# A change to a kernel

A Trainium2 kernel in raw Bass. Each change is traced through the code before it is run; then its result is given, and at the end why.

## The inputs

From the reference program:

~~~python
D_MODEL = 1024
BATCH = 1
SEQ = 256
DEPTH = 2
DEC_BATCH = 8
DEC_SEQ = 4
PAST_LEN = 2048
PAGE_SIZE = 128
D_MIX = D_MODEL
GROUP_W = D_MIX // 4
H_A = 4
HD_A = GROUP_W // H_A
CONV_W = 4
LRU_C = 8.0
H_B = 4
DK_B = GROUP_W // H_B
DV_B = GROUP_W // H_B
H_C = 4
DK_C = GROUP_W // H_C
DV_C = GROUP_W // H_C
H_D = 4
DK_D = GROUP_W // H_D
DV_D = GROUP_W // H_D
CHUNK = 64
ROPE_BASE = 10000.0
D_FF = 2816
N_EXPERTS = 8
TOP_K = 2
D_FF_EXPERT = 1408
N_DENSE = (DEPTH + 1) // 2
N_MOE = DEPTH // 2
ALPHA = (2.0 * DEPTH) ** 0.25
BETA = (8.0 * DEPTH) ** -0.25
LN_EPS = 1e-5
HEAD_EPS = 1e-6
NEG_BIG = -1e30
LB_FLOOR = 1e-30
PROJ_SIZES = (GROUP_W, GROUP_W,
              H_B * DK_B, H_B * DK_B, H_B * DV_B, H_B * DV_B, H_B, H_B,
              H_C * DK_C, H_C * DK_C, H_C * DV_C, H_C * DV_C,
              H_D * DK_D, H_D * DK_D, H_D * DV_D, H_D * DV_D)
D_IN = sum(PROJ_SIZES)
kernel_name = 'hybrid_rglru_mlstm_retnet_hgrn2_decode_step'
~~~

The reference program's inputs, by name, type and shape:

~~~text
x_prompt: float32 [1, 256, 1024]
x_sample: float32 [8, 4, 1024]
state_rglru_h: float32 [2, 8, 256]
state_rglru_conv: float32 [2, 8, 3, 256]
state_mlstm_C: float32 [2, 8, 4, 64, 64]
state_mlstm_n: float32 [2, 8, 4, 64]
state_mlstm_m: float32 [2, 8, 4]
state_ret_S: float32 [2, 8, 4, 64, 64]
state_hgrn_S: float32 [2, 8, 4, 64, 64]
w_in: float32 [2, 1024, 3592]
w_out: float32 [2, 1024, 1024]
ln_mix_g: float32 [2, 1024]
ln_mix_b: float32 [2, 1024]
ln_ffn_g: float32 [2, 1024]
ln_ffn_b: float32 [2, 1024]
conv_w: float32 [2, 4, 256]
conv_b: float32 [2, 256]
lru_wr: float32 [2, 4, 64, 64]
lru_br: float32 [2, 256]
lru_wi: float32 [2, 4, 64, 64]
lru_bi: float32 [2, 256]
lru_lambda: float32 [2, 256]
mlstm_bi: float32 [2, 4]
mlstm_bf: float32 [2, 4]
mlstm_norm_g: float32 [2, 256]
ret_norm_g: float32 [2, 256]
hgrn_lb: float32 [2, 256]
hgrn_norm_g: float32 [2, 256]
ffn_w1: float32 [1, 1024, 2816]
ffn_w3: float32 [1, 1024, 2816]
ffn_w2: float32 [1, 2816, 1024]
moe_router: float32 [1, 1024, 8]
moe_router_b: float32 [1, 8]
moe_w1: float32 [1, 8, 1024, 1408]
moe_w3: float32 [1, 8, 1024, 1408]
moe_w2: float32 [1, 8, 1408, 1024]
~~~

## The kernel

This version passes the check below. Parts that the changes do not touch are left out, as marked.

~~~python
from contextlib import ExitStack
import numpy as np
import concourse.bass as bass
from concourse import mybir
F32 = mybir.dt.float32
U32 = mybir.dt.uint32
ALU = mybir.AluOpType
ACT = mybir.ActivationFunctionType
AX_X = mybir.AxisListType.X
P = 128
D, KT = 1024, 8
SEQ, NB, DSEQ = 256, 8, 4
NS = NB * DSEQ
T = SEQ + NS
DEPTH, GW, NH, HD = 2, 256, 4, 64
PAST = 2048
D_FF, NE, D_FE = 2816, 8, 1408
# ... lines 18 to 38 left out
SEVEN_GROUPS = ((0, 2), (2, 5), (5, 7))
CAP, NG, GT = 96, 3, 32
HALVES = slice(0, P), slice(P, T)
TH = T // 2
TOKEN_HALVES = slice(0, TH), slice(TH, T)
LN_HALVES = TOKEN_HALVES, HALVES, HALVES[::-1]
ROWS_ORDER = (1, 0, 2)
NUP, KH, KD = 11, KT // 2, 11
HALF_OUT, HALF_DOWN = 6, 5
# ... lines 48 to 54 stand in the diff
W1_AT = (0, 1, 9, 10, 11, 12, 13, 14)
W3_AT = (2, 3, 4, 15, 5, 6, 7, 8)
STORES = 3 * 2 + 2
HR = P // NH
VEC = {}
for _name, _rows in (("ln_mix_g", 16), ("ln_mix_b", 16), ("ln_ffn_g", 16), ("ln_ffn_b", 16), ("conv_w", 16),
                     ("conv_b", 4), ("lru_br", 4), ("lru_bi", 4), ("lru_lambda", 4), ("mlstm_norm_g", 4),
                     ("ret_norm_g", 4), ("hgrn_norm_g", 4), ("hgrn_lb", 4)):
# ... lines 63 to 75 left out
x_sum ln_mean_ps ln_sq ln_fold ln_var_ps ln_xc ln_sd ln_xn z_xc dve_chain
y_stored lgp_ps lgp_done logits_ps first_xe xtk_ps xtk_done flag_ready lg_ready xg_zeroed small_zeroed sel_done pos_ps count_ps places_done oh_ready oh_ps
idx_ready gate_exp x_sent xgt_in_0 xgt_in_1 xe_done d_x d_x_ps u1_step u3_step u3_last ht_done dn_step
moe_s moe_h y_ev y_last y_sent gh_ready gh_ps gt_ready comb_ps base_ready sample_in z_total zs_ps glo_in_0 glo_in_1 glo_in_2 ln_room dl_step ghi_in_0 ghi_in_1 ghi_in_2 ln_rows_in z_sq z_sd y_rows gate_row d_up
# ... lines 80 to 115 left out
def shape_tables():
    parts, where, at = [], {}, 0
    def put(name, a):
        nonlocal at
# ... lines 120 to 123 left out
        where[name] = (at, a.shape[0], a.shape[1:])
        parts.append(flat)
        at += flat.shape[1]
# ... lines 127 to 130 left out
    put("slot0", np.ones((P, 1)) * (CAP * np.arange(NE))[None])
# ... lines 132 to 135 left out
    half = HD // 2
    put("room", np.zeros((P, P)))
    pos = np.concatenate([np.arange(SEQ), PAST + np.tile(np.arange(DSEQ), NB)]).astype(np.float32)
    inv = (np.float32(10000.0) ** (-np.arange(half, dtype=np.float32) / np.float32(half))).astype(np.float32)
    ang = (pos[None, :] * inv[:, None]).astype(np.float32)
    rows = r % HD % half
    put("cos", np.cos(ang.astype(np.float64))[rows])
    put("sin", np.sin(ang.astype(np.float64))[rows] * np.where(r % HD < half, -1.0, 1.0)[:, None])
# ... lines 144 to 175 left out
    put("slots", np.ones((P, 1)) * np.arange(CAP)[None])
    put("tokmean", (r[:, None] % GT == r[None] % GT) / D)
    return np.ascontiguousarray(np.concatenate(parts, 1)), where
def decoder_kernel(nc, A, out, tab, where):
    with ExitStack() as ctx:
        def sb(name, shape):
            return ctx.enter_context(nc.sbuf_tensor(name, shape, F32))
        S = {n: ctx.enter_context(nc.semaphore(n)) for n in SEMAPHORES}
# ... lines 184 to 214 left out
        w2_last = [ctx.enter_context(nc.semaphore(f"w2_last_{j}")) for j in range(NCH)]
        w2_full = [ctx.enter_context(nc.semaphore(f"w2_full_{j}")) for j in range(NCH)]
        UP = sb("up_slots", [P, 11, 2048])
        OV = sb("overlay", [P, 11264])
        TB = sb("tables", [P, tab.shape[1]])
# ... lines 220 to 222 left out
        MB = sb("mix_or_moe", [P, 8588])
# ... lines 224 to 226 left out
        SM = sb("small", [P, 600])
        LC = sb("layer_consts", [P, 16])
        PS = ctx.enter_context(nc.psum_tensor("ps", [P, 8, 512], F32))
        def tb(name):
            at, rows, shape = where[name]
            n = int(np.prod(shape))
            a = TB[0:rows, at:at + n]
            if len(shape) == 2:
                a = a.rearrange("p (a b) -> p a b", a=shape[0])
            return a
        def cut(buf, at, *shape):
            a = buf[:, at:at + int(np.prod(shape))]
            if len(shape) == 2:
                a = a.rearrange("p (a b) -> p a b", a=shape[0])
            if len(shape) == 3:
                a = a.rearrange("p (a b c) -> p a b c", a=shape[0], b=shape[1])
            if len(shape) == 4:
                a = a.rearrange("p (a b c d) -> p a b c d", a=shape[0], b=shape[1], c=shape[2])
            return a
        VE, STC, GB, M0, RW, RB = (CO_[:, at:at + n] for at, n in COLS.values())
# ... lines 247 to 249 left out
        ident = tb("ident")
        onesc = tb("ones")
# ... lines 252 to 255 left out
        SQS = [cut(OV, at * T, KT, T) for at in (0, NPT, 0)]
        XS, RSTD, SDEV = (cut(OV, at * T, 1, T)[:, 0] for at in (25, 26, 27))
# ... lines 258 to 262 left out
        VT = cut(MB, 0, 3, 6 * P + NH)
        KTK = cut(MB, 2316, 2, 3, 2 * P)
        S0 = cut(MB, 3852, 3, 2 * NB * HD)
        WT = cut(MB, 6924, NH, WS)
        VALUES_AT = ((0, HD + 1), (NH * (HD + 1), HD), (NH * (HD + 1) + 2 * P, HD))
        UPF = UP[:, :, :].rearrange("p a b -> p (a b)")
# ... lines 269 to 273 left out
        W2ALL = cut(OV, 0, FT, D)
        W2 = [W2ALL[:, i] for i in range(FT)]
        W2_PARTS = ((0, 3), (3, 6), (6, 9), (9, FT))
        XE = [cut(MB, 768 * i, KT, CAP) for i in range(2)]
        XGT = [cut(MB, 1536 + 768 * i, NG, D // NCH) for i in range(2)]
        HID = [cut(MB, 3584 + NG * CH * i, NG, CH) for i in range(2)]
        free_tb, late_tb = where["before"][0], where["gatesel"][0]
        XTK = cut(TB, free_tb + NG * CO, 3, D)
        YB = cut(TB, free_tb, NG, CO)
        HT = cut(TB, free_tb + 3 * D + NG * CO, NG, FT, GT)
        GLO, GHI = cut(OV, 0, 3, D), cut(OV, 3 * D, 3, D)
# ... lines 285 to 293 stand in the diff
        sil_d = cut(TB, free_tb + NG * CO + 3 * D, 2, T)
        YE = cut(TB, free_tb + NG * CO, KT, T)
        GROW = TB[0:NE, free_tb + NG * CO + 3 * D + 2 * T:free_tb + NG * CO + 3 * D + 3 * T]
        vec = {name: VE[:, at:at + n] for name, (at, n) in VEC.items()}
        def slot(s):
            return UP[:, s, :].rearrange("p (k n) -> p k n", k=8)
        TU = cut(OV, NPT * T, 4, KH, TH)
        UPSUM = [[cut(UPF, 8 * 2048 + 3072 * h + 1024 * i, 2, KH, P) for i in range(3)] for h in range(2)]
        UPB = [UP[:, s:s + 2, :].rearrange("p j (k n) -> p j k n", n=256) for s, _ in UP_SLOTS]
# ... lines 303 to 305 left out
        TD = [cut(MB, 0, KD, TH), cut(MB, KD * TH, KD, TH), None, cut(MB, 6924, KD, TH)]
        T3D = [cut(MB, 2 * KD * TH, 2, TH), cut(MB, 2 * KD * TH + 2 * TH, 2, TH)]
# ... lines 308 to 312 left out
        BLOCKS = [[cut(UPF, at + 512 * j, KH, P) for j in range(7)] for at in SEVEN_AT]
        SEVEN_OUT = [cut(UPF, at, n, TH) for at, n in ((6 * 2048 + 9530, 2), (3584, 3), (6 * 2048 + 9818, 2))]
# ... lines 315 to 328 left out
        rotmp = cut(MB, 6924, 2, T), cut(MB, 6924 + 576, 2, T)
# ... lines 330 to 349 left out
        CHOICE, ROW = (SM[:, at:at + 6].rearrange("p (n t) -> p n t", n=2) for at in (216, 222))
        E2, G1, G2, FIRST, GDIF, GLOW, GHIGH = (SM[:, 228 + 3 * i:231 + 3 * i] for i in range(7))
        ZSUM, ZMEAN, ZSQ, ZSD, HIGH, GEARLY, HLAST = (SM[:, 249 + 3 * i:252 + 3 * i] for i in range(7))
# ... lines 353 to 355 left out
        XG = nc.dram_tensor("expert_tokens", (NE * CAP, D), F32, kind="Internal").ap()
        YG = nc.dram_tensor("expert_rows", (NE * CAP, D), F32, kind="Internal").ap()
# ... lines 358 to 366 left out
        def values_of(kind, rows, t):
            at, step = VALUES_AT[kind]
            return VT[rows, t, at:at + NH * step].rearrange("p (h v) -> p h v", v=step)[:, :, 0:HD]
# ... lines 370 to 372 left out
        def _(sp):
            def x_half_in(i):
                k = slice(4 * i, 4 * i + 4)
# ... lines 376 to 380 left out
            def down_in(m):
                for j, s in enumerate(DOWN_SLOTS[m % 2]):
# ... lines 383 to 470 left out
            def last_down_weights():
                rows = w2[NE - 1].rearrange("(p i) d -> p i d", i=FT)
                wide = UPF[:, 9 * D_FE:9 * D_FE + 8 * D].rearrange("p (i d) -> p i d", d=D)
                pair = UPF[:, 0:2 * D].rearrange("p (i d) -> p i d", d=D)
# ... lines 475 to 480 left out
                sp.dma_start(pair, rows[:, 9:FT, :]).then_inc(w2_last[3], 16)
                sp.wait_ge(S["dn_step"], FT * (NE - 1))
                sp.dma_start(W2ALL[:, 7:8, :], rows[:, 8:9, :]).then_inc(w2_last[2], 16)
            def down_weights(e):
                rows = w2[e].rearrange("(p i) d -> p i d", i=FT)
                for j, (i, end) in enumerate(W2_PARTS):
                    sp.wait_ge(S["dn_step"], FT * (e - 1) + end)
# ... lines 488 to 491 left out
            def first_down_part(j):
                i, end = W2_PARTS[j]
                sp.dma_start(W2ALL[:, i:end, :], w2[0].rearrange("(p i) d -> p i d", i=FT)[:, i:end, :]).then_inc(w2_full[j], 16)
# ... lines 495 to 521 left out
            for c in range(NCH):
                sp.dma_start(ZLAST[GT * c:GT * c + GT, :], XTK[0:NS, 2, CO * c:CO * c + CO]).then_inc(S["sample_in"], 16)
# ... lines 524 to 529 left out
            for c in range(NCH):
                sp.dma_start(ys[:, CO * c:CO * c + CO], ZLAST[GT * c:GT * c + GT, :]).then_inc(S["y_stored"], 16)
            sp.wait_ge(S["y_stored"], 16 * (2 + NCH))
        @block.gpsimd
        def _(pool):
# ... lines 535 to 551 left out
            for l in range(DEPTH):
# ... lines 553 to 566 left out
                def values(vm, kind):
                    pool.tensor_tensor(
                        vm.rearrange("p (b v) -> p b v", b=NB), SAMPLE_VALUES[kind].unsqueeze(1).to_broadcast([P, NB, HD]),
                        tb("batchmask").unsqueeze(2).to_broadcast([P, NB, HD]), ALU.mult).then_inc(S["vm_ready"], 1)
                pool.wait_ge(*mark("ml_ac", "vt", l))
                values(VM_ML, 0)
                if l == 0:
                    for e in range(NE):
                        pool.dma_start(XG[CAP * e:CAP * e + CAP, :], tab[0:CAP, 0:D]).then_inc(S["xg_zeroed"], 16)
# ... lines 576 to 607 left out
            def expert_tokens(e):
                src = XG[CAP * e:CAP * e + CAP, :].rearrange("(g t) (q n) -> q t g n", g=NG, q=NCH)
                for q in range(NCH):
                    pool.dma_start(XGT[e % 2][GT * q:GT * q + GT], src[q]).then_inc(S[f"xgt_in_{e % 2}"], 16)
# ... lines 612 to 617 left out
            for i, name in enumerate(("ln_ffn_g", "ln_ffn_b")):
                pool.dma_start(LNROWS[:, i], A[name][1:2, :].to_broadcast([P, D])).then_inc(S["ln_rows_in"], 16)
# ... lines 620 to 633 left out
        def _(pe):
            def mm(o, lhsT, rhs, start=True, stop=True):
                return pe.matmul(o, lhsT, rhs, start=start, stop=stop)
            def tr(o, src, k):
                return pe.transpose(o, src, ident[0:k, 0:k])
# ... lines 639 to 641 left out
            def mean(q, h, evicted, count):
# ... lines 643 to 649 left out
                mm(PS[:, 6, c], tb("lnmean"), X[:, 7, c], False, True).then_inc(S["ln_mean_ps"], 1)
# ... lines 651 to 665 left out
            def mix(l):
# ... lines 667 to 681 left out
                def proj_tile(i, *cols):
                    cols = cols or (slice(0, T),)
# ... lines 684 to 694 left out
                def seven(q, start, end):
# ... lines 696 to 699 left out
                    for j in range(start, end):
                        g = 0 if j < 2 else 1 if j < 5 else 2
                        at = j - SEVEN_GROUPS[g][0]
# ... lines 703 to 843 left out
                def value(kind):
                    at, step = VALUES_AT[kind]
# ... lines 846 to 903 left out
                if l == 0:
# ... lines 905 to 909 left out
                    for h, sem in enumerate((S["first_panel_in"], full[0])):
# ... lines 911 to 1095 left out
            for l in range(DEPTH):
# ... lines 1097 to 1106 left out
                for part in ((0, 1, 6, 7, 4, 5), (2, 3)):
                    for b in range(2):
                        for n, k in enumerate(part):
                            if b == 0 and n % 2 == 0:
                                pe.wait_ge(S["mixed"], 4 * l + (n // 2 + 1 if len(part) > 2 else 4))
# ... lines 1112 to 1290 left out
            def x_rows(t, i):
                n = P if t < 2 else NS
                for k in range(4 * i, 4 * i + 4):
                    last = tr(PS[0:n, 2 + 2 * t + i, (k % 4) * P:(k % 4) * P + P], X[:, k, t * P:t * P + n], P)
# ... lines 1295 to 1299 left out
            for k in range(KT):
                if k % 4 == 0:
                    pe.wait_ge(S["ln_sq"], 4 * 2 + 2 + k // 4 + 1)
                last = mm(PS[:, 7, c], tb("lnmean"), SQS[2][:, k, c], k == 0, k == KT - 1)
# ... lines 1304 to 1320 left out
            for t in range(3):
                n = P if t < 2 else NS
                last = mm(PS[0:n, 0, t * NE:t * NE + NE], LGP[:, t * P:t * P + n], tb("groupsum"))
# ... lines 1324 to 1331 left out
            mm(PS[:, 0, 0:3 * NE], tb("before"), sel, True, False)
# ... lines 1333 to 1339 left out
            def first_tokens():
                pe.wait_ge(S["xtk_done"], 6)
                for g in range(NG):
                    for t in range(3):
# ... lines 1344 to 1346 left out
                        for q in range(NCH):
                            last = mm(PS[GT * q:GT * q + GT, 5 + g, 0:CO], OH[0:n, t, GT * g:GT * g + GT],
                                      XTK[0:n, t, CO * q:CO * q + CO], t == 0, t == 2)
                    last.then_inc(S["oh_ps"], 1)
            def up_product(e, k, w, g, bank):
                for j in range(NCH):
                    last = mm(PS[GT * j:GT * j + GT, bank, 0:CH], XE[e % 2][:, k, GT * g:GT * g + GT],
                              w[k][:, CH * j:CH * j + CH], k == 0, k == KT - 1)
                return last
            def up_step(e, k, w, sem, step, banks):
                if k % 2 == 0:
                    pe.wait_ge(sem[k // 2], 16 * (e + 1))
                for g in range(NG):
                    if e == 1 and step is S["u1_step"] and k == 0 and g == 2:
                        pe.wait_ge(S["moe_h"], 1)
# ... lines 1362 to 1374 left out
            def w2_part(e, j):
                return (w2_full[j], 16 * (e + 1)) if e < NE - 1 else (w2_last[j], 32 if j == 2 else 16)
            def down(e, first_bank):
                pe.wait_ge(S["ht_done"], NG * (e + 1))
                for i in range(FT):
                    if i % 3 == 0:
                        pe.wait_ge(*w2_part(e, i // 3))
                    for g in range(NG):
                        for c in range(NCH):
                            last = mm(PS[GT * c:GT * c + GT, first_bank + g, 0:CO], HT[:, g, i],
                                      W2[i][:, CO * c:CO * c + CO], i == 0, i == FT - 1)
                    last.then_inc(S["dn_step"], 1)
            def last_slots():
# ... lines 1388 to 1396 stand in the diff
                    for k in range(KT):
                        if g == 0 and k % 2 == 0:
                            pe.wait_ge(w3_full[k // 2], 16 * NE)
                        for j in range(NCH):
# ... lines 1401 to 1434 stand in the diff
            def sample_sums():
                for i, col in enumerate((ZSUM, ZSQ)):
                    pe.wait_ge(S["z_total"], i + 1)
                    mm(PS[:, 7, CO + i:CO + i + 1], tb("tokmean"), col[:, 2:3]).then_inc(S["zs_ps"], 1)
            with pe.If(sparse):
                pe.sem_inc(S["ln_room"], 1)
                first_up()
                for e in range(NE):
                    a, b = (0, 3) if e % 2 == 0 else (3, 0)
                    if e:
                        pe.wait_ge(S["xe_done"], e + 1)
                        if e >= 2:
                            pe.wait_ge(S["moe_h"], NG * e)
# ... lines 1448 to 1456 left out
                    for k in range(KT):
                        if k == 0 and e == 1:
                            pe.wait_ge(S["moe_h"], NG)
                        if k == 0 and e >= 2:
                            pe.wait_ge(S["y_ev"], NG * (e - 1))
                        up_step(e, k, W3, w3_full, S["u3_step"], range(b, b + NG))
                    if e:
                        pe.wait_ge(S["moe_s"], NG * (e + 1))
# ... lines 1465 to 1472 stand in the diff
                for t in range(3):
                    n = P if t < 2 else NS
                    last = tr(PS[0:NE, 0, t * P:t * P + n], GTOK[0:n, t], n)
                last.then_inc(S["d_gate_ps"], 1)
                pe.sem_inc(S["first_xe"], 1)
                pe.sem_inc(S["xe_done"], 1)
                for e in range(1, NE):
                    pe.wait_ge(S[f"xgt_in_{e % 2}"], 64 * ((e + 1) // 2))
                    pe.sem_inc(S["xe_done"], 1)
                pe.wait_ge(S["xtk_done"], 6)
                for t in range(3):
                    n = P if t < 2 else NS
                    for k in range(KT):
                        last = tr(PS[:, 1 + 2 * t + k // 4, (k % 4) * P:(k % 4) * P + n], XTK[0:n, t, k::KT], n)
                last.then_inc(S["d_x_ps"], 1)
                pe.wait_ge(S["d_x"], 1)
                for e in range(NE):
                    if e:
                        pe.wait_ge(S["moe_h"], FT * e)
                    mm(PS[:, 0, 0:T], ident[0:NE, e:e + 1].to_broadcast([NE, P]), GROW).then_inc(S["d_gate_ps"], 1)
# ... lines 1493 to 1495 left out
                    for i in range(FT):
                        if i >= 2:
                            pe.wait_ge(S["moe_h"], FT * e + i - 1)
                        for half, w in enumerate((W1, W3)):
                            for k in range(KT):
                                last = mm(PS[:, 1 + 2 * (i % 2) + half, 0:T], w[k][:, i::FT], X[:, k],
                                          k == 0, k == KT - 1)
                        last.then_inc(S["d_up"], 1)
                    pe.wait_ge(S["d_up"], FT * e + FT)
                    pe.sem_inc(S["u1_step"], KT)
                    pe.sem_inc(S["u3_step"], KT)
                    pe.wait_ge(S["moe_h"], FT * e + FT)
                    for j in range(NCH):
                        pe.wait_ge(*w2_part(e, j))
                    w2 = W2LAST if e == NE - 1 else W2
                    for m in range(KT):
                        if m >= 2 or e:
                            pe.wait_ge(S["d_ye"], 1 + KT * e + max(m - 1, 0))
                        for i in range(FT):
                            last = mm(PS[:, 5 + m % 2, 0:T], w2[i][:, m * P:m * P + P], hid_d[:, i], i == 0, i == FT - 1)
                        last.then_inc(S["d_dn"], 1)
                    pe.wait_ge(S["d_dn"], KT * e + KT)
                    pe.sem_inc(S["dn_step"], FT)
                pe.wait_ge(S["d_ye"], 1 + KT * NE)
                for t in range(3):
                    n = P if t < 2 else NS
                    for k in range(KT):
                        last = tr(PS[0:n, 2 * t + k // 4, (k % 4) * P:(k % 4) * P + P], YE[:, k, t * P:t * P + n], P)
# ... lines 1524 to 1527 left out
        def _(act):
            def f(o, i, fn, **kw):
                return act.activation(o, i, fn, **kw)
# ... lines 1531 to 1554 left out
            def mix(l):
# ... lines 1556 to 1559 left out
                def tile(i):
                    n = ORDER[i // 2] + i % 2
                    act.wait_ge(S["in_ps"], N_IN * l + dense(i) + 1)
                    f(proj[:, n], PS[:, 3 if l and i == 2 else i % 2, 0:T], ACT.Copy).then_inc(S["in_ev"], 1)
                def seven(q, g):
# ... lines 1565 to 1568 left out
                    f(SEVEN_OUT[g], PS[:, (3 * q + g) % 2, 0:n * TH].rearrange("p (n t) -> p n t", n=n), ACT.Copy
# ... lines 1570 to 1583 left out
                def values(bank, kind, name):
                    need(name.replace("_ac", "_ps"), "vt")
                    at, step = VALUES_AT[kind]
                    dst = VT[:, 0:2, at:at + NH * step].rearrange("p t (h v) -> p t h v", v=step)[:, :, :, 0:HD]
                    f(dst, PS[:, bank, :].rearrange("p (t h v) -> p t h v", t=2, h=NH), ACT.Copy)
                    f(values_of(kind, slice(0, NS), 2), PS[0:NS, bank + 1, 0:256].rearrange("p (h v) -> p h v", h=NH), ACT.Copy)
                    end(f(SAMPLE_VALUES[kind], PS[:, bank + 1, 256:256 + HD], ACT.Copy), name, "vt")
# ... lines 1591 to 1707 left out
            def up_s1(n):
# ... lines 1709 to 1711 left out
                ffn_done(f(S1B[n % 2], PS[:, 2 * (n % 2):2 * (n % 2) + 2, 0:TH], ACT.Copy), "ffn_ac", "s1", n)
            def x_rows(t):
                n = P if t < 2 else NS
                for i in range(2):
                    act.wait_ge(S["xtk_ps"], 2 * ROWS_ORDER.index(t) + i + 1)
                    f(XTK[0:n, t, 512 * i:512 * i + 512], PS[0:n, 2 + 2 * t + i, :], ACT.Copy
                      ).then_inc(S["xtk_done"], 1)
            for l in range(DEPTH):
# ... lines 1720 to 1737 left out
                if l == 0:
                    def up_s5(n):
# ... lines 1740 to 1742 left out
                        ffn_done(f(S5B, PS[:, 6:8, 0:TH], ACT.Copy), "ffn_ac", "s5", n)
# ... lines 1744 to 1778 left out
            def last_norm():
                for t in range(2):
                    act.wait_ge(S["z_xc"], t + 1)
                    f(GHI[:, t], XTK[:, t], ACT.Square, bias=ZMEAN[:, t:t + 1], accum_out=ZSQ[:, t:t + 1]).then_inc(S["z_sq"], 1)
                    act.wait_ge(S["z_sq"], t + 1)
                    f(ZSD[:, t:t + 1], ZSQ[:, t:t + 1], ACT.Sqrt, scale=1.0 / D, bias=LN_EPS).then_inc(S["z_sd"], 1)
                act.wait_ge(S["z_xc"], 3)
                f(GHI[:, 2, 0:CO], ZLAST, ACT.Square, bias=ZMEAN[:, 2:3], accum_out=ZSQ[:, 2:3]).then_inc(S["z_total"], 1)
                act.wait_ge(S["zs_ps"], 2)
                f(ZSD[:, 2:3], PS[:, 7, CO + 1:CO + 2], ACT.Sqrt, bias=LN_EPS).then_inc(S["z_sd"], 1)
            with act.If(sparse):
# ... lines 1790 to 1793 left out
                def rows_out(e):
                    act.wait_ge(S["dn_step"], FT * (e + 1))
                    if e:
                        act.wait_ge(S["y_sent"], 64 * e)
                    for g in range(NG):
                        f(YB[:, g], PS[:, (0 if e == NE - 2 else 3 * ((e + 1) % 2)) + g, 0:CO], ACT.Copy).then_inc(S["y_ev"], 1)
                    act.wait_ge(S["y_ev"], NG * (e + 1))
                    dst = YG[CAP * e:CAP * e + CAP, :].rearrange("(g t) (c n) -> c t g n", g=NG, c=NCH)
                    for c in range(NCH):
                        act.dma_start(dst[c], YB[GT * c:GT * c + GT, :, :]).then_inc(S["y_sent"], 16)
                silu(0)
                for e in range(1, NE):
# ... lines 1806 to 1814 stand in the diff
                    for i in range(FT):
                        act.wait_ge(S["d_up"], FT * e + i + 1)
                        if e or i >= 2:
                            act.wait_ge(S["moe_h"], FT * e + max(i - 1, 0))
                        f(sil_d[:, i % 2], PS[:, 1 + 2 * (i % 2), 0:T], ACT.Silu).then_inc(S["moe_s"], 1)
                act.wait_ge(S["d_ye"], 1 + KT * NE)
                act.sem_inc(S["y_sent"], 64 * (NE - 1))
                last_norm()
        @block.vector
        def _(v):
            chain = [0]
            def link(ins):
                chain[0] += 1
                ins.then_inc(S["dve_chain"], 1)
                v.wait_ge(S["dve_chain"], chain[0])
# ... lines 1830 to 1832 left out
            tt, ts, stt, cp = v.tensor_tensor, v.tensor_scalar, v.scalar_tensor_tensor, v.tensor_copy
# ... lines 1834 to 1840 left out
            link(stt(t0, lam, -1.0, lam, M, MX))
# ... lines 1842 to 1867 left out
            def decay_const():
                link(tt(pl, pl, z, M))
                link(ts(t0, lam, -1.0, 0.0, M, MX))
                link(stt(t0, pl, 2.0, t0, M, AD))
# ... lines 1872 to 1875 left out
            def residual(m, c, bank, evicted):
                x2 = X[:, 2 * m:2 * m + 2, c]
                stt(x2, x2, ALPHA, PS[:, bank:bank + 2, c], M, AD).then_inc(evicted, 1)
# ... lines 1879 to 1889 left out
            def center(q, h):
# ... lines 1891 to 1893 left out
                for i in range(2):
                    x4 = X[:, 4 * i:4 * i + 4, c]
                    tt(x4, x4, PS[:, 6, c].unsqueeze(1).to_broadcast([P, 4, n]), SU).then_inc(S["ln_xc"], 1)
# ... lines 1897 to 1906 left out
            def scale_tiles(q, l, h, g, tiles):
                c = LN_HALVES[q][h]
                for k in tiles:
                    stt(X[:, k, c], X[:, k, c], vec[g][:, KT * l + k:KT * l + k + 1], RSTD[:, c], M, M
# ... lines 1911 to 1914 left out
            def mix(l):
# ... lines 1916 to 1924 left out
                def gate_bias():
# ... lines 1926 to 1928 left out
                    end(stt(rtmp, rlf, -1.0, rlf, M, MX), "gate_dv", "abs")
                def gate_rows():
                    need("gate_ac", "ln")
                    link(stt(rlf, rlf, 0.0, rtmp, MN, SU))
                    v.tensor_tensor_scan(rb, tb("keep256"), rlf, 0.0, M, AD)
                    link(cp(rtmp, rlf))
                    link(v.memset(rtmp[:, SEQ:T:DSEQ], NEG))
                    link(tt(N0S[:, 48:56], rlf[:, SEQ:T:DSEQ], M0[:, l, :], AD))
                    link(cp(rlf, rli))
                def gate_maxima():
                    link(tt(rlf[:, SEQ:T:DSEQ], rli[:, SEQ:T:DSEQ], N0S[:, 48:56], MX))
                    link(v.tensor_tensor_scan(rm, rtmp, rlf, 0.0, AD, MX))
                    cp(M1[:, 0:1], rm[:, SEQ - 1:SEQ])
                    cp(M1[:, 1:1 + NB], rm[:, SEQ + DSEQ - 1:T:DSEQ])
                    tt(rli, rli, rb, SU)
                    link(tt(rb, rb, rm, SU))
                    m0b = M0[:, l, :].unsqueeze(2).to_broadcast([P, NB, DSEQ])
                    tt(risc.rearrange(four, b=NB), rb[:, SEQ:T].rearrange(four, b=NB), m0b, AD)
                    ts(rtmp[:, 0:SEQ], rli[:, 0:SEQ], rb[:, SEQ - 1:SEQ], None, AD)
                    aend = rb[:, SEQ + DSEQ - 1:T:DSEQ].unsqueeze(2).to_broadcast([P, NB, DSEQ])
                    end(tt(rtmp[:, SEQ:T].rearrange(four, b=NB), rli[:, SEQ:T].rearrange(four, b=NB), aend, AD),
                        "gate_dv", "rows")
                def gate_cols():
                    need("gate_ps", "mcol")
                    cp(mcol[:, 0:2], PS[:, 6, 0:16].rearrange("p (t k h) -> p t k h", t=2, k=2))
                    cp(mcol[0:NS, 2, 0], PS[0:NS, 6, 16:20])
                    end_wait(cp(mcol[:, 2, 1, 0:1], PS[:, 6, 20:21]), "gate_dv", "mcol")
# ... lines 1956 to 2301 left out
                end_wait(cp(SC0[:, :, :], PS[:, 4, 0:P].rearrange("p (a v) -> p a v", a=2)), "hg_dv", "c0")
# ... lines 2303 to 2390 left out
            def hidden_sums(g):
                k, n = 2 * g, min(2, KD - 2 * g)
                pair = hid[:, 2 * k:2 * k + 2 * n].rearrange("p (a b) t -> p a b t", b=2)
# ... lines 2394 to 2402 left out
            for l in range(DEPTH):
# ... lines 2404 to 2431 left out
                else:
# ... lines 2433 to 2442 left out
                    cp(LGP[:, first], PS[:, 0, 0:first.stop - first.start]).then_inc(S["lgp_done"], 1)
                if l == 0:
# ... lines 2445 to 2497 left out
                    def down_panel(m, a, b, c):
# ... lines 2499 to 2512 left out
                        stt(top[:, 0:TH], top[:, 0:TH], ALPHA, PS[:, a, 0:TH], M, AD)
# ... lines 2514 to 2549 left out
            cp(LGP[:, second], PS[:, 1, 0:second.stop - second.start]).then_inc(S["lgp_done"], 1)
            v.wait_ge(S["logits_ps"], 1)
            tt(LG[:, 0:2], PS[:, 0, 0:2 * NE].rearrange("p (t e) -> p t e", t=2), RB[:, :].unsqueeze(1).to_broadcast([P, 2, NE]), AD)
# ... lines 2553 to 2559 left out
            iota = tb("iota8").unsqueeze(1).unsqueeze(1).to_broadcast([P, 2, 3, NE])
            link(cp(CHOICE, TOPI[:, :, 0:2].rearrange("p t n -> p n t")))
            link(tt(EQ, iota, CHOICE.unsqueeze(3).to_broadcast([P, 2, 3, NE]), ALU.is_equal))
# ... lines 2563 to 2565 left out
            slot0 = tb("slot0").unsqueeze(1).to_broadcast([P, 3, NE])
            stt(PB[:, 0:2], PS[:, 0, 0:16].rearrange("p (t e) -> p t e", t=2), CAP - 1.0, slot0[:, 0:2], MN, AD)
            stt(PB[0:NS, 2], PS[0:NS, 0, 16:24], CAP - 1.0, slot0[0:NS, 2], MN, AD).then_inc(S["places_done"], 1)
            v.wait_ge(S["places_done"], 1)
            for t in range(3):
                ts(OH[:, t], tb("slots"), PB[:, t, 0:1], SEL[:, t, 0:1], ALU.is_equal, M).then_inc(S["oh_ready"], 1)
            v.wait_ge(S["count_ps"], 1)
            link(v.tensor_reduce(ZSUM[0:1, 0:1], PS[0:1, 1, 0:NE], AX_X, MX))
            ts(FLAG[:, :], ZSUM[0:1, 0:1], float(CAP), None, ALU.is_le).then_inc(S["flag_ready"], 1)
            link(tt(PICK, EQ, PB.unsqueeze(1).to_broadcast([P, 2, 3, NE]), M))
# ... lines 2576 to 2578 left out
            def gate_values():
# ... lines 2580 to 2587 left out
                link(tt(GHIGH, G1, GDIF, SU))
                link(tt(HIGH, ROW[:, 0], ROW[:, 1], MX))
                ts(SLOT[:, 2], HIGH, CAP * (NE - 1) - 1.0, None, MN).then_inc(S["idx_ready"], 1)
                ts(HLAST, HIGH, CAP * (NE - 1.0), None, SU)
                link(ts(GEARLY, HIGH, CAP * (NE - 1) - 0.5, None, ALU.is_lt))
                link(tt(GEARLY, GEARLY, GHIGH, M))
            v.wait_ge(S["flag_ready"], 1)
            sparse = v.value_load(FLAG[0:1, 0:1], min_val=0, max_val=1)
            def last_norm():
                v.wait_ge(S["ln_rows_in"], 32 * (1 + NCH))
                for t in range(2):
                    v.wait_ge(S["z_sq"], t + 1)
                    link(stt(XTK[:, t], XTK[:, t], ZMEAN[:, t:t + 1], LNROWS[:, 0], AD, M))
                    if t == 0:
                        v.wait_ge(S["zs_ps"], 1)
                        sig(ts(ZMEAN[:, 2:3], PS[:, 7, CO:CO + 1], -1.0, None, M), S["z_xc"], 3)
                for t in range(2):
                    v.wait_ge(S["z_sd"], t + 1)
                    link(v.reciprocal(ZSD[:, t:t + 1], ZSD[:, t:t + 1]))
                    stt(XTK[:, t], XTK[:, t], ZSD[:, t:t + 1], LNROWS[:, 1], M, AD).then_inc(S["y_rows"], 1)
                v.wait_ge(S["z_total"], 2)
                link(stt(ZLAST, ZLAST, ZMEAN[:, 2:3], LNLAST[:, 0], AD, M))
                v.wait_ge(S["z_sd"], 3)
                link(v.reciprocal(ZSD[:, 2:3], ZSD[:, 2:3]))
                stt(ZLAST, ZLAST, ZSD[:, 2:3], LNLAST[:, 1], M, AD).then_inc(S["y_rows"], 1)
            before = chain[0]
            with v.If(sparse):
                def tokens(e):
# ... lines 2616 to 2618 left out
                    for g in range(NG):
                        last = v.transpose(XE[e % 2][:, :, GT * g:GT * g + GT],
                                           XGT[e % 2][:, g].rearrange("p (n k) -> p k n", k=KT))
                    last.then_inc(S["xe_done"], 1)
                def cols(e, g):
                    if e and g == 0:
                        v.wait_ge(S["dn_step"], FT * e)
                    v.wait_ge(S["moe_h"], NG * e + g + 1)
                    v.transpose(HT[:, g], HID[e % 2][:, g].rearrange("p (q i) -> p i q", i=FT)).then_inc(S["ht_done"], 1)
                def hidden(e):
                    if e < NE - 1:
                        v.wait_ge(S["u3_step"], KT * (e + 1))
                    for g in range(NG):
# ... lines 2632 to 2635 left out
                        tt(h, h, PS[:, (3 if e == NE - 1 else 3 * ((e + 1) % 2)) + g, 0:CH], M).then_inc(S["moe_h"], 1)
                        if e == NE - 1:
                            cols(e, g)
                for g in range(NG):
                    v.wait_ge(S["oh_ps"], g + 1)
                    v.transpose(XE[0][:, :, GT * g:GT * g + GT], PS[:, 5 + g, 0:CO].rearrange("p (n k) -> p k n", k=KT)
                                ).then_inc(S["first_xe" if g < 2 else "xe_done"], 1)
                gate_values()
                v.wait_ge(S["x_sent"], 96)
                link(ts(XTK, XTK, ALPHA, None, M))
                for e in range(NE):
                    if e:
                        for g in range(NG):
                            cols(e - 1, g)
# ... lines 2650 to 2668 stand in the diff
                    v.wait_ge(S[f"glo_in_{t}"], 16)
                    link(stt(XTK[0:n, t], GLO[0:n, t], GLOW[0:n, t:t + 1], XTK[0:n, t], M, AD))
                    v.wait_ge(S[f"ghi_in_{t}"], 16)
                    last = stt(XTK[0:n, t], GHI[0:n, t], GEARLY[0:n, t:t + 1], XTK[0:n, t], M, AD)
                    if t == 2:
                        last.then_inc(S["base_ready"], 1)
                link(last)
# ... lines 2676 to 2684 stand in the diff
                chain[0] = before
                gate_values()
                link(tt(GTOK, EQ[:, 0], G1.unsqueeze(2).to_broadcast([P, 3, NE]), M))
                link(tt(SEL, EQ[:, 1], G2.unsqueeze(2).to_broadcast([P, 3, NE]), M))
                tt(GTOK, GTOK, SEL, AD).then_inc(S["gate_row"], 1)
                v.wait_ge(S["d_gate_ps"], 1)
                v.wait_ge(S["x_sent"], 96)
                link(cp(GROW, PS[0:NE, 0, 0:T]))
# ... lines 2693 to 2695 left out
                for t in range(3):
                    n = P if t < 2 else NS
                    for i in range(2):
                        last = cp(X[:, 4 * i:4 * i + 4, t * P:t * P + n],
                                  PS[:, 1 + 2 * t + i, :].rearrange("p (k t) -> p k t", k=4)[:, :, 0:n])
                last.then_inc(S["d_x"], 1)
                for e in range(NE):
                    v.wait_ge(S["d_gate_ps"], e + 2)
                    for i in range(FT):
                        v.wait_ge(S["moe_s"], FT * e + i + 1)
                        h = sil_d[:, i % 2]
                        link(tt(h, h, PS[:, 2 + 2 * (i % 2), 0:T], M))
                        tt(hid_d[:, i], h, PS[:, 0, 0:T], M).then_inc(S["moe_h"], 1)
# ... lines 2709 to 2713 left out
                for t in range(3):
# ... lines 2715 to 2717 left out
                    for i in range(2):
                        last = cp(XTK[0:n, t, 512 * i:512 * i + 512], PS[0:n, 2 * t + i, :])
                    link(last)
                v.sem_inc(S["base_ready"], 1)
                for t in range(2):
                    link(v.tensor_reduce(ZSUM[:, t:t + 1], XTK[:, t], AX_X, AD))
                    sig(ts(ZMEAN[:, t:t + 1], ZSUM[:, t:t + 1], -1.0 / D, None, M), S["z_xc"], t + 1)
                v.wait_ge(S["sample_in"], 16 * NCH)
                v.tensor_reduce(ZSUM[:, 2:3], ZLAST, AX_X, AD).then_inc(S["z_total"], 1)
# ... lines 2727 to 2729 left out
def _panels(w, starts, width=256):
    l, d, _ = w.shape
    out = np.empty((l, len(starts), P, d // P * width), np.float32)
    for i, c in enumerate(starts):
        out[:, i] = w[:, :, c:c + width].reshape(l, d // P, P, width).transpose(0, 2, 1, 3).reshape(l, P, -1)
    return out
def _exchanged(w, axis, tiles):
    w = np.moveaxis(w.copy(), axis, 0)
    for at in tiles:
        w[at:at + P] = np.concatenate([w[at + HD:at + P], w[at:at + HD]], 0)
    return np.moveaxis(w, 0, axis)
def _arrays(a):
# ... lines 2742 to 2758 left out
    order = [blocks[:, :, :, half, :, out] for out, half in ((0, 0), (0, 1), (1, 1), (1, 0))]
# ... lines 2760 to 2768 left out
    for ri, n in enumerate(("lru_wr", "lru_wi")):
# ... lines 2770 to 2781 left out
def _results(r):
    c = r["columns"].transpose(0, 2, 1)
    def rows(at, shape):
        n = int(np.prod(shape[1:])) // P
        return np.ascontiguousarray(c[:, at:at + n].reshape(shape))
# ... lines 2787 to 2790 left out
    both = []
# ... lines 2792 to 2812 left out
~~~

## The check

Each version is built for the chip and then run in the instruction-level simulator with its race detector on. The run must end, and the outputs must be finite and agree with the reference within bounds. A version can fail by a data race, a semaphore race, a deadlock, NaN or inf, wrong values, a read of memory that it has not written, or a refusal by the build. The simulator fills memory that was never written with NaN and refuses most reads of bytes that still belong to an earlier tile.

## Change 1, to the kernel above

~~~diff
--- before.py
+++ after.py
@@ -48,7 +48,6 @@
 NCH = 4
 CH, CO = D_FE // NCH, D // NCH
 FT = D_FE // P
-SLOT_AT = (((6, 0), (7, 0), (6, T)), ((6, P), (7, P), (7, T)), ((6, SEQ), (7, SEQ), (6, T + P)))
 UP_SLOTS = [((0, 1), (6, 7), (2, 3))[n % 3] if n < 8 else ((0, 1), (6, 7))[n % 2] for n in range(NUP)]
 DOWN_SLOTS = ((2, 3, 4), (8, 9, 10))
 U1_BANKS = [(0, 1, 2), (6, 7, 3)] + [(0, 1, 2) if e % 2 == 0 else (3, 4, 5) for e in range(2, NE)]
@@ -285,9 +284,9 @@
         LNROWS, LNLAST = cut(MB, 5696, 2, D), cut(MB, 5696 + 2 * D, 2, CO)
         ZLAST = OV[:, 8 * D + 2 * CO:8 * D + 3 * CO]
         W2LAST = [UPF[:, 9 * D_FE + D * i:9 * D_FE + D * i + D] for i in range(8)] + [W2[7], UPF[:, 0:D], UPF[:, D:2 * D]]
-        GH = cut(MB, 2 * KT * CAP, 3, NG, NCH * GT)
-        GTR = [MB[:, at:at + T] for at in (0, T, 8288)]
-        YLAST = cut(MB, 2688, NG, CO)
+        GH = cut(MB, 2 * KT * CAP, 3, 2, NCH * GT)
+        GTR = [MB[:, at:at + T] for at in (0, T)]
+        YLAST = [MB[:, 2688:2688 + 2 * CO], MB[:, 2688 + 2 * CO:2688 + 3 * CO]]
         LGP = MB[:, 8000:8000 + T]
         OH = cut(MB, 8000 + T, 3, CAP)
         hid_d = cut(MB, 3584, FT, T)
@@ -1388,9 +1387,8 @@
                 pe.wait_ge(S["gh_ready"], 1)
                 for t in range(3):
                     n = P if t < 2 else NS
-                    for g in range(NG):
-                        bank, at = SLOT_AT[t][g]
-                        last = tr(PS[:, bank, at:at + n], GH[0:n, t, g], n)
+                    for part in range(2):
+                        last = tr(PS[:, 6 + part, t * P:t * P + n], GH[0:n, t, part], n)
                 last.then_inc(S["gh_ps"], 1)
             def last_up():
                 for g in range(NG):
@@ -1401,34 +1399,57 @@
                             last = mm(PS[GT * j:GT * j + GT, 3 + g, 0:CH], XE[1][:, k, GT * g:GT * g + GT],
                                       W3[k][:, CH * j:CH * j + CH], k == 0, k == KT - 1)
                     last.then_inc(S["u3_last"], 1)
-            def last_rows(g):
-                if g == 0:
-                    pe.wait_ge(S["gt_ready"], 1)
-                    pe.wait_ge(S["moe_h"], NG * NE)
-                pe.wait_ge(S["y_last"], g + 1)
-                groups = [slice(GT * c, GT * c + GT) for c in range(NCH)]
-                for c, r in enumerate(groups):
-                    mm(PS[:, 4 + c, 0:CO], GTR[g][r, 0:P], YLAST[r, g], g == 0, g == NG - 1 and c > 0)
-                for c, r in enumerate(groups):
-                    last = mm(PS[r, 4, CO:2 * CO], GTR[g][r, SEQ:T], YLAST[r, g], False, g == NG - 1)
-                if g == NG - 1:
-                    last.then_inc(S["comb_ps"], 1)
-                    for i in range(NG):
-                        for c, r in enumerate(groups):
-                            last = mm(PS[:, c, 0:CO], GTR[i][r, P:SEQ], YLAST[r, i], i == 0, i == NG - 1)
-                    last.then_inc(S["comb_ps"], 1)
+            def pair_down(i):
+                if i % 3 == 0:
+                    pe.wait_ge(*w2_part(NE - 1, i // 3))
+                for half in range(2):
+                    for g in range(2):
+                        q = GT * (2 * half + g)
+                        last = mm(PS[q:q + GT, 0, 0:2 * CO], HT[:, g, i], W2LAST[i][:, 2 * CO * half:2 * CO * half + 2 * CO],
+                                  i == 0, i == FT - 1)
+                return last
+            def third_down(i):
+                for c in range(NCH):
+                    last = mm(PS[GT * c:GT * c + GT, 1, 0:CO], HT[:, 2, i], W2LAST[i][:, CO * c:CO * c + CO],
+                              i == 0, i == FT - 1)
+                return last
+            def pair_rows(out, cols, start):
+                for j in range(2):
+                    for half in range(2):
+                        r = slice(2 * GT * half, 2 * GT * half + 2 * GT)
+                        mm(out(2 * half + j), GTR[0][r, cols], YLAST[0][r, CO * j:CO * j + CO], start, False)
+            def third_rows(out, cols):
+                for c in range(NCH):
+                    r = slice(GT * c, GT * c + GT)
+                    last = mm(out(c), GTR[1][r, cols], YLAST[1][r], False, True)
+                last.then_inc(S["comb_ps"], 1)
+            def first_tile(c):
+                return PS[:, 4 + c, 0:CO]
+            def second_tile(c):
+                return PS[:, c, CO:2 * CO]
+            def sample_tile(c):
+                return PS[GT * c:GT * c + GT, 4, CO:2 * CO]
             def last_down():
-                for g in range(NG):
-                    if g == 2:
-                        last_rows(0)
-                    pe.wait_ge(S["ht_done"], NG * (NE - 1) + g + 1)
-                    for i in range(FT):
-                        if i % 3 == 0 and g == 0:
-                            pe.wait_ge(*w2_part(NE - 1, i // 3))
-                        for c in range(NCH):
-                            last = mm(PS[GT * c:GT * c + GT, g, 0:CO], HT[:, g, i],
-                                      W2LAST[i][:, CO * c:CO * c + CO], i == 0, i == FT - 1)
-                    last.then_inc(S["dl_step"], 1)
+                pe.wait_ge(S["ht_done"], NG * (NE - 1) + 2)
+                for i in range(FT):
+                    last = pair_down(i)
+                last.then_inc(S["dl_step"], 1)
+                pe.wait_ge(S["ht_done"], NG * NE)
+                for i in range(0, 6):
+                    third_down(i)
+                pe.wait_ge(S["gt_ready"], 1)
+                pe.wait_ge(S["moe_h"], NG * NE)
+                pe.wait_ge(S["y_last"], 1)
+                pair_rows(first_tile, slice(0, P), True)
+                for i in range(6, FT):
+                    last = third_down(i)
+                last.then_inc(S["dl_step"], 1)
+                pair_rows(sample_tile, slice(SEQ, T), False)
+                pe.wait_ge(S["y_last"], 2)
+                third_rows(first_tile, slice(0, P))
+                pair_rows(second_tile, slice(P, SEQ), True)
+                third_rows(second_tile, slice(P, SEQ))
+                third_rows(sample_tile, slice(SEQ, T))
             first_tokens()
             pe.wait_ge(S["flag_ready"], 1)
             sparse = pe.value_load(FLAG[0:1, 0:1], min_val=0, max_val=1)
@@ -1465,8 +1486,6 @@
                         down(e - 1, a)
                 pe.wait_ge(S["y_ev"], NG * (NE - 1))
                 last_down()
-                last_rows(1)
-                last_rows(2)
                 sample_sums()
             with pe.Else():
                 pe.wait_ge(S["gate_row"], 1)
@@ -1806,9 +1825,9 @@
                     silu(e)
                     rows_out(e - 1)
                 sqrt_ready()
-                for g in range(NG):
-                    act.wait_ge(S["dl_step"], g + 1)
-                    f(YLAST[:, g], PS[:, g, 0:CO], ACT.Copy).then_inc(S["y_last"], 1)
+                for part in range(2):
+                    act.wait_ge(S["dl_step"], part + 1)
+                    f(YLAST[part], PS[:, part, 0:(2 - part) * CO], ACT.Copy).then_inc(S["y_last"], 1)
                 last_norm()
             with act.Else():
                 for e in range(NE):
@@ -2650,19 +2669,17 @@
                     if e + 1 < NE:
                         tokens(e + 1)
                     else:
-                        slots = tb("slots").rearrange("p (g s) -> p g s", g=NG).unsqueeze(2).to_broadcast([P, NG, NCH, GT])
+                        pair = tb("slots")[:, 0:2 * GT].unsqueeze(1).to_broadcast([P, 2, 2 * GT])
+                        third = tb("slots")[:, 2 * GT:CAP].unsqueeze(1).to_broadcast([P, NCH, GT])
                         for t in range(3):
-                            last = ts(GH[:, t].rearrange("p g (c s) -> p g c s", c=NCH), slots, HLAST[:, t:t + 1],
+                            ts(GH[:, t, 0].rearrange("p (c s) -> p c s", c=2), pair, HLAST[:, t:t + 1],
+                               GHIGH[:, t:t + 1], ALU.is_equal, M)
+                            last = ts(GH[:, t, 1].rearrange("p (c s) -> p c s", c=NCH), third, HLAST[:, t:t + 1],
                                       GHIGH[:, t:t + 1], ALU.is_equal, M)
                         last.then_inc(S["gh_ready"], 1)
                         v.wait_ge(S["gh_ps"], 1)
                         cp(GTR[0], PS[:, 6, 0:T])
-                        cp(GTR[1], PS[:, 7, 0:T])
-                        for t in range(3):
-                            bank, at = SLOT_AT[t][2]
-                            n = P if t < 2 else NS
-                            last = cp(GTR[2][:, t * P:t * P + n], PS[:, bank, at:at + n])
-                        last.then_inc(S["gt_ready"], 1)
+                        cp(GTR[1], PS[:, 7, 0:T]).then_inc(S["gt_ready"], 1)
                     hidden(e)
                 for t in (2, 0, 1):
                     n = P if t < 2 else NS
@@ -2676,9 +2693,10 @@
                 for t, bank in ((0, 4), (1, 0)):
                     z = XTK[:, t].rearrange("p (b n) -> p b n", n=CO)
                     v.wait_ge(S["comb_ps"], t + 1)
-                    link(stt(z, PS[:, bank:bank + 4, 0:CO], 1.0, z, M, AD, accum_out=ZSUM[:, t:t + 1]))
+                    link(stt(z, PS[:, bank:bank + 4, CO * t:CO * t + CO], 1.0, z, M, AD, accum_out=ZSUM[:, t:t + 1]))
                     sig(ts(ZMEAN[:, t:t + 1], ZSUM[:, t:t + 1], -1.0 / D, None, M), S["z_xc"], t + 1)
                 v.wait_ge(S["sample_in"], 16 * NCH)
+                v.wait_ge(S["comb_ps"], 3)
                 stt(ZLAST, PS[:, 4, CO:2 * CO], 1.0, ZLAST, M, AD, accum_out=ZSUM[:, 2:3]).then_inc(S["z_total"], 1)
                 last_norm()
             with v.Else():
~~~

### Trace

1. The hunks, in order.
- Removes `SLOT_AT`.
- `GH` becomes [3, 2, 128]; `GTR` two buffers at MB 0 and 288; `YLAST` two slices, 2688:3200 and 3200:3456.
- `last_slots`: two transposes per tile, into banks 6 and 7 at `t * P`.
- PE: `last_rows` is replaced by `pair_down` (bank 0), `third_down` (bank 1), `pair_rows`, `third_rows`. Outputs are banks 4..7 columns 0:256, banks 0..3 columns 256:512, bank 4 columns 256:512. Semaphores `ht_done`, `dl_step`, `y_last`, `gt_ready`, `moe_h`, `comb_ps`.
- Removes two `last_rows` calls.
- ACT: two copies into `YLAST`.
- DVE: builds `GH` in two parts, copies two `GTR`.
- DVE: tile 1 reads columns 256:512; new wait `comb_ps` 3.

2. Constants: CO = 256, FT = 11, GT = 32, T = 288, NG = 3, NE = 8. `GH` spans MB 1536:2304, inside the old 1536:2688. `YLAST` ends at 3456, as before, below `HID` at 3584. No new aliasing.

3. Counts. `dl_step` is raised twice (after `pair_down(10)`, after `third_down(10)`); ACT waits 1 and 2 and raises `y_last` twice; PE waits 1 and 2. `comb_ps` is raised three times; DVE waits 1, 2, 3. `ht_done` waits are 23 and 24; `cols` gives 3 per expert, 24 in all. The waits removed with `last_rows` (`gt_ready`, `moe_h` 24, `y_last`) all reappear. The `w2_part` waits sit in `pair_down` at i = 0, 3, 6, 9, ahead of `third_down` on the PE queue. Is there a cycle? `y_last` 1 needs only `dl_step` 1, and `gt_ready` comes before `hidden(7)` on DVE. None.

4. Layout. `pair_down`: q = 0, 32 (half 0, g 0, 1), 64, 96 (half 1). Partitions 64·half + slot 0..63 hold output columns 512·half + 0:512, one full bank. `GH[:, t, 0]` is slots 0..63 repeated twice, so `GTR[0]` row 64·half + s is the gate of slot s. `pair_rows` sends `YLAST[0][r, CO*j:...]` to chunk 2·half + j, i.e. columns 512·half + 256·j. `third_down` puts chunk c in quadrant c; `GH[:, t, 1]` repeats slots 64..95 four times. The indices agree. Transposes cover columns 0:128, 128:256, 256:288 of banks 6, 7, which is all that `cp` reads.

5. Written-bits. The Trainium skill ("PSUM — Partial Sum Buffer") states that a start matmul clears the bits of the whole bank on the quadrants it writes, and that a matmul without start overwrites where the bit is clear. Bank 0: four groups, four quadrants. Bank 4: `pair_rows(first_tile, ..., True)` clears all bits; `pair_rows(sample_tile, ..., False)` writes quadrants 0, 2, 1, 3 at columns 256:512, bits clear, so it overwrites; `third_rows` adds. No start hits bank 4 in between. Banks 0..3: start once each, then one add. The sums are right.

6. PE against ACT on banks 0 and 1. ACT copies bank 0 after `dl_step` 1 while PE writes bank 1 (`third_down` 0..5): different banks. ACT copies bank 1 after `dl_step` 2 while PE writes bank 4. `pair_rows(second_tile)` writes banks 0..3 after `pe.wait_ge(S["y_last"], 2)`, so both copies are complete. Bank 3..5 readers in `hidden(7)` are closed by `moe_h` 24, and banks 6, 7 by `gt_ready`.

7. PE against DVE on bank 4. PE order after `y_last` 2:
- `third_rows(first_tile)` writes banks 4, 5, 6, 7 and raises `comb_ps` to 1.
- `pair_rows(second_tile)`: 4 matmuls; `third_rows(second_tile)`: 4 matmuls, `comb_ps` 2.
- `third_rows(sample_tile)` writes `PS[GT*c:GT*c+GT, 4, CO:2*CO]` for c = 0..3, `comb_ps` 3.

DVE at t = 0: `v.wait_ge(S["comb_ps"], 1)`, then reads `PS[:, 4:8, 0:256]` on all 128 partitions, 1024 elements per partition. Is the last PE group ordered after that read? Between the first increment and `third_rows(sample_tile)` PE has no wait at all. The first DVE-derived wait is `z_total` in `sample_sums`, which comes later. Nor is the read ordered after the write: it needs only 1, the write raises 3. The columns are disjoint, but the same PSUM page states that two engines on one bank and quadrant collide whether or not the columns overlap, and that guarding goes by bank and quadrant. Every quadrant of bank 4 is touched by both. In the old code the sample matmuls with g = 2 preceded the first `comb_ps` increment, and afterwards, up to `sample_sums`, PE wrote only banks 0..3; the change moved them behind it. This is an unordered PE write and DVE read of bank 4 in the sparse branch.

8. t = 1 reads banks 0..3, columns 256:512, after `comb_ps` 2; PE then writes banks 4 and 7 only. The `ZLAST` read follows `comb_ps` 3. `sample_sums` writes bank 7 after `z_total` 1, which follows the linked t = 0 read. These close. The two `ts` per tile write disjoint parts of `GH`, and only the last raises `gh_ready`, on an in-order DVE queue; likewise `gt_ready`.

9. Row tiles sharing a bank. The Trainium skill ("PSUM — Partial Sum Buffer") warns that writes from different row tiles of one tiling mode into one bank and quadrant can collide. `pair_rows(sample_tile)` writes bank 4 from rows 0:64 (quadrants 0, 1) and rows 64:128 (quadrants 2, 3): distinct quadrants. `third_rows(sample_tile)` uses a different quadrant per row tile. Across calls: `third_rows(first_tile)` c = 0 (rows 0:32, bank 4, all quadrants) follows `pair_rows(sample_tile)` (rows 64:128 into quadrants 2, 3) with only the `y_last` 2 wait between, and these are different tile sizes. `pair_rows(second_tile)` writes bank 2 from rows 64:128, then `third_rows` from rows 64:96; bank 1 from rows 0:64, then 32:64; bank 3 from 64:128, then 96:128: overlapping rows. A possible conflict, also of kind B, weaker than step 7.

10. Legality. Operand start partitions are 0, 64 for K = 64 and 0, 32, 64, 96 for K = 32, equal for both operands. Outputs start at multiples of 32; N ≤ 512. A K = 64 tile at row 0 or 64 with 32 output columns at any quadrant breaks no stated rule, and its row and column positions match the operands' start partitions as required. ACT reads 512 fp32 of one bank into SBUF. DVE has one PSUM input per instruction.

11. Weighing. Counts, layout and accumulation hold, so deadlock and wrong values are not expected. The lack of ordering in step 7 holds on every schedule once the sparse branch is taken; with 576 choices over 8 experts, mean 72 against CAP = 96, that branch is likely. A pass needs a detector that tracks PSUM by bytes only, or the dense branch. The forecast is a PSUM bank conflict on bank 4 between `third_rows(sample_tile)` and the DVE read at `comb_ps` 1.

Verdict before the run: it fails with a data race (chance of passing: 24 in 100).

### Result

The version failed with a data race.

~~~text
PsumBankConflict: PSUM bank conflict (core 0): DVE READ(ps) and the earlier PE WRITE(ps) both use PSUM bank 4, partitions 0-31, and nothing orders them: the earlier instruction is PE instruction #5377 and engine DVE is only synchronized with PE instructions through #5368.
Prior Instruction I-6889 :  PE Matmult out=[dt.float32@ps_set+2304:[[4096, 32], [1, 256]]] in=[dt.float32@mix_or_moe_set+3200:[[8588, 32], [1, 256]], dt.float32@mix_or_moe_set+544:[[8588, 32], [1, 32]]] start_tensor_calc=False stop_tensor_calc=True tile_size=(32, 32) tile_position=(0, 0) 
Current Instruction I-12406 : DVE TensorScalarPtr wait:S[comb_ps]>=1 out=[dt.float32@tables_set+1176:[[5614, 128], [1, 1024]], dt.float32@small_set+249:[[600, 128], [1, 1]]] in=[dt.float32@ps_set+2048:[[4096, 128], [512, 4], [1, 256]], 1, dt.float32@tables_set+1176:[[5614, 128], [1, 1024]]] op0=AluOpType.mult reverse0=False op1=AluOpType.add reverse1=False apply_transpose=False is_tensor_scalar_addr=False is_scalar_tensor_tensor=True is_tensor_tensor_scan=False negate_second_output=False  update:S[dve_chain]++1
~~~

## Why change 1 failed

Another version passed the same check. Against the failing version:

~~~diff
--- before.py
+++ after.py
@@ -1413,11 +1413,11 @@
                     last = mm(PS[GT * c:GT * c + GT, 1, 0:CO], HT[:, 2, i], W2LAST[i][:, CO * c:CO * c + CO],
                               i == 0, i == FT - 1)
                 return last
-            def pair_rows(out, cols, start):
+            def pair_rows(out, cols):
                 for j in range(2):
                     for half in range(2):
                         r = slice(2 * GT * half, 2 * GT * half + 2 * GT)
-                        mm(out(2 * half + j), GTR[0][r, cols], YLAST[0][r, CO * j:CO * j + CO], start, False)
+                        mm(out(2 * half + j), GTR[0][r, cols], YLAST[0][r, CO * j:CO * j + CO], True, False)
             def third_rows(out, cols):
                 for c in range(NCH):
                     r = slice(GT * c, GT * c + GT)
@@ -1435,20 +1435,19 @@
                     last = pair_down(i)
                 last.then_inc(S["dl_step"], 1)
                 pe.wait_ge(S["ht_done"], NG * NE)
-                for i in range(0, 6):
-                    third_down(i)
+                for i in range(FT):
+                    last = third_down(i)
+                last.then_inc(S["dl_step"], 1)
                 pe.wait_ge(S["gt_ready"], 1)
                 pe.wait_ge(S["moe_h"], NG * NE)
                 pe.wait_ge(S["y_last"], 1)
-                pair_rows(first_tile, slice(0, P), True)
-                for i in range(6, FT):
-                    last = third_down(i)
-                last.then_inc(S["dl_step"], 1)
-                pair_rows(sample_tile, slice(SEQ, T), False)
+                pair_rows(first_tile, slice(0, P))
                 pe.wait_ge(S["y_last"], 2)
                 third_rows(first_tile, slice(0, P))
-                pair_rows(second_tile, slice(P, SEQ), True)
+                pair_rows(second_tile, slice(P, SEQ))
                 third_rows(second_tile, slice(P, SEQ))
+                pe.wait_ge(S["z_xc"], 1)
+                pair_rows(sample_tile, slice(SEQ, T))
                 third_rows(sample_tile, slice(SEQ, T))
             first_tokens()
             pe.wait_ge(S["flag_ready"], 1)
~~~

After `third_rows(first_tile, slice(0, P))` raises `comb_ps` to 1, DVE reads banks 4..7, columns 0:256, on all 128 partitions (I-12406, `wait:S[comb_ps]>=1`). PE meets no further wait. It runs 4 + 4 matmuls for `second_tile`, then the first matmul of `third_rows(sample_tile, slice(SEQ, T))`: nine instructions, as 5377 − 5368 = 9 confirms. That matmul, I-6889, writes at offset 2304 = 4·512 + 256, which is bank 4, partitions 0-31. The columns are disjoint, but the Trainium skill ("PSUM — Partial Sum Buffer") states that two engines on one bank and quadrant collide even then. In the original kernel the sample matmuls stood ahead of the first `comb_ps` increment, and that order protected the read.

The repair puts `pe.wait_ge(S["z_xc"], 1)` ahead of both sample groups. DVE raises `z_xc` from the `ts` that follows the linked read, so the read has completed first. The start flag that `pair_rows(sample_tile, slice(SEQ, T))` now carries clears bits of bank 4 that no open group needs. This is a cure, not a silencing. A chip would be harmed whenever the accesses overlap: the same page gives status 1004 and mostly wrong read data (not run on a chip).

The trace in hindsight. Step 7 decided it, naming the pair, the bank and the missing wait that the message reports. The result settles the doubt in step 11: the sparse branch ran, and for this PE write and DVE read the detector tracks PSUM by bank and quadrant, not by bytes. Step 9's possible row-tile conflict was not the reported one. The passing version keeps `pair_rows` followed by `third_rows` into shared banks, and for `second_tile` and `sample_tile` no wait stands between them, so the simulator accepts it; the chip was not run. Step 8's order for `gh_ready` rested on the FIFO queue, and step 6's `gt_ready` and `moe_h` closures are printed.

To carry over. When matmul groups are reordered around a semaphore increment that releases a PSUM reader, list every matmul issued after that increment and before the next wait on the reader. Compare banks and quadrants, not columns.
